# A change to a kernel

A Trainium2 kernel in raw Bass. Each change is traced through the code before it is run; then its result is given, and at the end why.

## The inputs

From the reference program:

~~~python
D_MODEL = 1024
BATCH = 1
SEQ = 512
DEPTH = 2
N_MIXERS = 2
N_A = (DEPTH + 1) // 2
N_B = DEPTH // 2
EPS = 1e-6
M_HEADS = 8
M_DV = D_MODEL // M_HEADS
M_DK = M_DV // 2
M_CHUNK = 128
GATE_CAP = 15.0
A_IN = 2 * M_HEADS * M_DK + 2 * D_MODEL + 2 * M_HEADS
G_CHUNK = 128
G_FFN = 4 * D_MODEL
G_HALF = G_FFN // 2
G_GROUP = 128
G_GROUPS = G_HALF // G_GROUP
FFN_HIDDEN = 4 * D_MODEL
DEPTH_2 = 1
Q_BLOCK = 128
H_A = 8
QK_NOPE = 128
QK_ROPE = 64
V_DIM = 128
Q_LORA = 256
KV_LORA = 128
ROPE_THETA = 10000.0
H_B = 16
KV_B = 4
GROUP = H_B // KV_B
HD_B = 64
WINDOW = 128
NUM_BUCKETS = 32
MAX_DISTANCE = 128
D_FF = 2816
CONV_W = 3
W_IN_SIZES = (Q_LORA, KV_LORA + QK_ROPE, H_B * HD_B, KV_B * HD_B, KV_B * HD_B, D_MODEL, D_MODEL)
W_IN_COLS = sum(W_IN_SIZES)
W_IN_SPLITS = tuple(int(s) for s in np.cumsum(W_IN_SIZES)[:-1])
_drawn_inputs = setup_inputs
def setup_inputs(seed=0):
    out = dict(first_inputs(seed))
    for name, value in second_inputs(seed + 1).items():
        if name != "x":
            out[name + "_2"] = value
    return out
def setup_inputs(seed=0):
    import zlib
    import numpy as np
    out = dict(_drawn_inputs(seed))
    spreads = {}
    factors = {'b_b_in': 7.853,
     'b_ln_g': 3.307,
     'b_ln_b': 8.0,
     'norm1_g_2': 5.248,
     'q_a_norm_g_2': 8.0,
     'kv_a_norm_g_2': 8.0,
     'sinks_2': 8.0,
     'conv_b_2': 19.99,
     'norm2_g_2': 7.882}
    for name, (base, spread) in spreads.items():
        noise = np.random.default_rng([zlib.crc32(name.encode()), seed]).standard_normal(out[name].shape)
        drawn = base * np.exp(spread * noise) if base else spread * noise
        out[name] = __import__('jax').numpy.asarray(drawn.astype(out[name].dtype))
    for name, factor in factors.items():
        out[name] = (out[name] * factor).astype(out[name].dtype)
    return out
~~~

## The kernel

This version passes the check below. Parts that the changes do not touch are left out, as marked.

~~~python
import math
from contextlib import ExitStack
import numpy as np
import concourse.bass as bass
from concourse import mybir
F32 = mybir.dt.float32
F32R = mybir.dt.float32r
I32 = mybir.dt.int32
ALU = mybir.AluOpType
ACT = mybir.ActivationFunctionType
AX = mybir.AxisListType.X
P = 128
S = 512
D = 1024
KB = D // P
NC = S // P
EPS = 1e-6
HID = 4 * D
# ... lines 19 to 23 left out
QL, KVL, ROPE = 256, 128, 64
# ... lines 25 to 35 left out
for rows in ROWS:
# ... lines 37 to 44 left out
CONV = [(0, 8), (8, 8), (16, 6)]
# ... lines 46 to 53 left out
BOUNDS = {"a_out": 0, "ffn0": 1, "b_out": 2, "ffn1": 3, "out2": 4}
G0 = {"ffn0": 0, "ffn1": HID // P}
GHI0 = {"ffn0": 0, "ffn1": HID // P}
HALF = S // 2
ADA_HEAD = 8
OTHER = {"W": "U", "U": "W"}
CONV_HOMES = []
for _, nb in CONV:
    n = nb // 2 + 2
    first = OTHER[CONV_HOMES[-1][-1]] if CONV_HOMES else "W"
# ... lines 64 to 85 left out
GATE_TILES = [(half, j) for j in range(4) for half in (1, 0)]
# ... lines 87 to 91 left out
def program(nc, A, out):
    ctx = ExitStack()
    with ctx:
# ... lines 95 to 114 left out
        def sem(name):
            if name not in sems:
                sems[name] = ctx.enter_context(nc.semaphore(name))
            return sems[name]
        X = at("x_res", "X", [P, NC, D])
        xT = at("x_turned", "X", [P, KB, S])
        h_hi = at("h_hi", "H", [P, KB, S], F32R)
        h_lo = at("h_lo", "H", [P, KB, S], F32R, 16384)
        g_hi = at("g_hi", "G", [P, KB, S], F32R)
        g_lo = at("g_lo", "G", [P, KB, S], F32R, 16384)
# ... lines 125 to 132 left out
        def pair_of(where, kc=KB):
# ... lines 134 to 137 left out
        ada_raw = at("ada_raw", "AD", [P, KB, 256])
# ... lines 139 to 153 left out
        ident, keep_neg, keep01, rot = (cst[:, i * P:(i + 1) * P] for i in range(4))
# ... lines 155 to 175 left out
        bank = [ctx.enter_context(nc.psum_tensor(f"bank{i}", [P, S], F32)) for i in range(8)]
# ... lines 177 to 183 left out
        block = ctx.enter_context(nc.Block())
# ... lines 185 to 290 left out
        def _(sp):
# ... lines 292 to 298 left out
            for i, rows in enumerate(ROWS):
                r = 0
                for name, n in rows:
                    names = "abcd"[:len(A[name].shape)]
                    src = A[name].rearrange(" ".join(names) + " -> (" + " ".join(names) + ")")
                    src = src.rearrange("(r p) -> r p", p=P)
                    r0 = P if (name, n) == ("conv_w_2", 4) else 0
                    sp.dma_start(rows_sb[i][r:r + n, :], src[r0:r0 + n, :]).then_inc(sem("rows_in"), 16)
# ... lines 307 to 310 left out
            def tile_in(slot, dst, src, t):
                sp.wait_ge(sem("split_done"), t - 1)
                sp.dma_start(dst, src).then_inc(sem(f"tile_in{slot}"), 16)
# ... lines 314 to 337 left out
            def t5_rows(i):
                rows = slice(8 * i, 8 * i + 8)
                sp.dma_start(t5_dram[:, rows], bandm[:].unsqueeze(1).broadcast_to([WH, 8, 512])).then_inc(sem("t5_out"), 16)
            def ffn(i, t0, with_t5=False):
                w1, w2 = A["ffn_w1"][i], A["ffn_w2"][i].rearrange("(g r) n -> r g n", r=D)
                def group(g, t5_tile=None):
# ... lines 344 to 347 left out
                    rows = w2[:, bass.ds(g, 1), :].rearrange("r g n -> r (g n)")
                    for j in range(4):
                        tile_in(j % 2, r3(j % 2), cols(rows, j * 256, 256), t0 + 8 * g + 4 + j)
# ... lines 351 to 370 left out
            ffn(0, T0["ffn0"], with_t5=True)
            sp.wait_ge(sem("ffn_g"), G0["ffn0"] + 4 + HID // P)
            gy_write(1)
            gy_read(1)
            n_tiles(A["b_w_in"][0], T0["b_in"], 4, 2 * D)
            sp.wait_ge(sem("h_ready0"), 8 * BOUNDS["ffn0"] + 2)
            sp.dma_start(bin_bc[:], row_bc(A["b_b_in"][:, 2 * D:4 * D])).then_inc(sem("bin_in"), 16)
            n_tiles(A["b_w_in"][0], T0["b_in"] + 4, 4, 2 * D + 1024)
            sp.wait_ge(sem("t5_out"), 16 * 16)
            for half in range(2):
                sp.wait_ge(sem(f"h_ready{half}"), 8 * BOUNDS["ffn0"] + 8)
# ... lines 382 to 395 left out
            sp.wait_ge(sem("ffn_g"), G0["ffn1"] + 4 + HID // P)
# ... lines 397 to 401 left out
            for half in range(2):
                sp.wait_ge(sem(f"h_ready{half}"), 8 * BOUNDS["ffn1"] + 8)
# ... lines 404 to 409 left out
            for i in range(2):
                src = cols(A["w_q_b_2"][0], i * 768, 768)
# ... lines 412 to 414 left out
            def gate_tile(g):
                half, j = GATE_TILES[g]
# ... lines 417 to 419 left out
            sp.wait_ge(sem("block_done"), N0["low"] + sum(LOW))
# ... lines 421 to 443 left out
            for b0, nb in CONV:
# ... lines 445 to 449 left out
                for j in range(4):
                    src = down[:, b0:b0 + nb, j * 256:j * 256 + 256]
# ... lines 452 to 460 left out
        def _(pe):
# ... lines 462 to 494 left out
            def ada_rows4(n, a):
                pe.wait_ge(sem("ada_summed"), a + 4)
                for g in range(4):
                    mm = pe.matmul(bank[4][32 * g:32 * g + 32, 0:256], ones[:, 0:32], acc4[g], start=True, stop=True)
                mm.then_inc(sem("ada_rows_mm"), 1)
            def ada_turn4(n):
                pe.wait_ge(sem("ada_rows"), n)
                for j in range(2):
                    mm = pe.matmul(bank[5][:, 4 * j:4 * j + 4], ada_row4[:, j * P:j * P + P], ident[:, 0:P:32],
                                   start=True, stop=True)
                mm.then_inc(sem("ada_mm"), 4)
            def ada_sums(i):
# ... lines 507 to 514 left out
                mm.then_inc(sem("ada_rows_mm"), 1)
# ... lines 516 to 544 left out
            def tok_pair(t, q, where, hi, lo, kc=KB, ready=None, groups=((0,), (1,), (2,), (3,)), before=None, after=None):
                pe.wait_ge(sem("split_done"), t + 2)
                both = pair_of(where, kc)
                for cs in groups:
                    for c in cs:
                        evacuated(c, q)
                    for k in range(kc):
                        if cs[0] == 0 and ready:
                            pe.wait_ge(ready[0], ready[1] + k + 1)
                        if before:
                            before(cs[0], k)
                        for c in cs:
                            tok_step(both, c, k, kc, hi, lo)
                    if after:
                        after(cs[-1])
            def tok_singles(t, q, hi, lo, ready, outer):
                for s in range(2):
                    pe.wait_ge(sem("split_done"), t + s + 1)
                    wh, wl = (x.rearrange("p (k n) -> p k n", k=KB) for x in slot("W", s))
                    def step(c, k):
                        h_c, l_c = hi[:, k, c * P:c * P + P], lo[:, k, c * P:c * P + P]
# ... lines 566 to 570 left out
                    if s == 0 and outer:
                        for c in range(NC):
                            evacuated(c, q)
                        for k in range(KB):
                            pe.wait_ge(ready, k + 1)
# ... lines 576 to 578 left out
                    for c in range(NC):
                        if s == 0:
                            evacuated(c, q)
                        for k in range(KB):
# ... lines 583 to 598 stand in the diff
                    if (c, k) == first_at:
                        if name == "a_out":
                            pe.wait_ge(sem("ada_added"), 1)
                        if name == "ffn0":
                            pe.wait_ge(sem("ada_added"), 2)
# ... lines 604 to 615 stand in the diff
                    hs = slice(half * HALF, half * HALF + HALF)
                    wh, wl = (w[:, k * 256 + b * P:k * 256 + b * P + P] for w in slot("W", s))
                    for j, (x, y) in enumerate([(wh, h_hi[:, k, hs]), (wh, h_lo[:, k, hs]), (wl, h_hi[:, k, hs])]):
                        mm = pe.matmul(bank[2 * s + b][:, hs], x, y, start=(k == 0 and j == 0), stop=(k == KB - 1 and j == 2))
                    if half and k == KB - 1:
                        mm.then_inc(sem("block_done"), 1)
                pe.wait_ge(sem("split_done"), t + 2)
# ... lines 623 to 632 stand in the diff
                        if k == 0 and m == 3:
                            evacuated(m, q)
                        step(0, m // 2, m % 2, k)
                for s in range(2):
                    for k in range(KB):
                        if s == 0 and k % 2 == 0:
                            pe.wait_ge(sem("h_ready1"), 8 * kb_ + k + 2)
                        for b in range(2):
                            step(1, s, b, k)
            def gate_step(t, b):
                if (t, b) == (2, 1):
                    pe.wait_ge(sem("gw_split"), 1)
                    for k in range(KB):
                        for j, (x, y) in enumerate([(gw_hi, h_hi), (gw_hi, h_lo), (gw_lo, h_hi)]):
                            mm = pe.matmul(bank[7][:], x[:, k], y[:, k], start=(k == j == 0), stop=(k == KB - 1 and j == 2))
                    mm.then_inc(sem("gates_mm"), 1)
                if t == 4:
                    for c in (2 * b, 2 * b + 1):
                        if b:
                            pe.wait_ge(sem("k_tok"), c - 1)
                        elif c:
# ... lines 654 to 657 left out
                        for pair in range(4):
                            mm = pe.transpose(bank[6 + c % 2][:, pair * P:pair * P + P], kT[:, pair, c * P:c * P + P], ident)
# ... lines 660 to 673 left out
            def o_steps(n_end):
                for n in range(gate_n[0], n_end):
                    i, k = n // KB, n % KB
                    t, b = 8 + i // 2, i % 2
                    s = t % 2
                    if k == 0:
                        if b == 0:
                            pe.wait_ge(sem("split_done"), t + 1)
                        if i:
                            evacuated((i - 1) % 4, 5 + (i - 1) // 4)
                    wh, wl = (w[s][:].rearrange("p (k n) -> p k n", k=KB)[:, k, b * P:b * P + P] for w in (w_hi, w_lo))
                    for j, (x, y) in enumerate([(wh, h_hi[:, k]), (wh, h_lo[:, k]), (wl, h_hi[:, k])]):
                        mm = pe.matmul(bank[6][:], x, y, start=(k == 0 and j == 0), stop=(k == KB - 1 and j == 2))
                    if k == KB - 1:
                        mm.then_inc(sem("block_done"), 1)
                gate_n[0] = n_end
# ... lines 690 to 699 left out
            def mixer():
# ... lines 701 to 739 left out
                def to_state(c):
# ... lines 741 to 745 left out
                        pe.matmul(bank[0][64 * (h % 2):64 * (h % 2) + 64, h // 2 * P:h // 2 * P + P], kw[:, h * DK:h * DK + DK],
                                  v_tok[:, c, h * P:h * P + P], start=True, stop=True)
                    for pair in range(4):
# ... lines 749 to 756 stand in the diff
                            pe.wait_ge(sem("m_gated"), 2 * c)
                        elif c or hg:
                            pe.wait_ge(sem("m_gated"), 2 * c + hg)
                        for j in range(4):
                            mm = pe.transpose(o[:, j * P:j * P + P], T[2 + hg][:, j * P:j * P + P], ident)
                        mm.then_inc(sem("m_turned"), 1)
# ... lines 763 to 768 stand in the diff
                    o_steps(12 + 16 * c)
                    from_state(c + 1)
                    o_steps(16 + 16 * c)
# ... lines 772 to 778 stand in the diff
                pe.wait_ge(sem("split_done"), T0["a_out"] + 1)
                for b in range(2):
                    evacuated(2 + b, N0["a_out"] // 4)
# ... lines 782 to 784 left out
                turn_hh(NC - 1)
            pe.wait_ge(sem("cst_in"), 16)
            pe.wait_ge(sem("x_in"), 16 * NC)
            for b in range(KB):
                if b >= 4:
                    pe.wait_ge(sem("x_copied"), b - 3)
                for c in range(NC):
                    mm = pe.transpose(bank[b % 4][:, c * P:c * P + P], x_tok[:, c, b * P:b * P + P], ident)
# ... lines 793 to 797 left out
            for i, rows in enumerate(ROWS):
                n = sum(k for _, k in rows)
                mm = pe.transpose(bank[4][:, c0:c0 + n], rows_sb[i][0:n, :], ident[0:n, 0:n])
# ... lines 801 to 830 left out
            for i in range(1, 4):
                for s in range(2):
                    tile(2 * i + s, s, i, h_hi, h_lo, tok=i in (2, 3), after_block=a_in_block,
# ... lines 834 to 848 left out
            tile(t0 + 1, 1, q0, g_hi, g_lo, tok=True, banks=(0, 1))
# ... lines 850 to 852 left out
            last_pair("a_out", t0 + 2, q0 + 1, "U", g_hi, g_lo)
            def ffn(name, first, ada):
                t0, q0 = T0[name], N0[name] // 4
                def group(g, ada=ada, last=False, after=None):
                    if after:
                        first_pair(after, t0, q0)
                    def ada_up(t, b):
# ... lines 860 to 878 stand in the diff
                group(3, last=True)
                last_pair(name, t0 + 30, q0 + 15, "U", g_hi, g_lo)
# ... lines 881 to 892 stand in the diff
            pe.wait_ge(sem("sgu_in"), 48)
            for j in range(4):
                for g in range(4 * j, 4 * j + 4):
                    mm = pe.transpose(bank[4 + j][:, (g % 4) * P:(g % 4) * P + P], ws_raw[:, g, :], ident)
                mm.then_inc(sem("ws_turned"), 1)
            for s in range(2):
                tile(t0 + 12 + s, s, q0 + 6, h_hi, h_lo)
# ... lines 900 to 911 left out
            for s in range(2):
                tile(t0 + 14 + s, s, q0 + 7, h_hi, h_lo, after_block=sgu)
            t0, q0 = T0["b_out"], N0["b_out"] // 4
            tok_singles(t0, q0, h_hi, h_lo, sem("sgu_split"), True)
            tok_pair(t0 + 2, q0 + 1, "U", h_hi, h_lo)
            tok_pair(t0 + 4, q0 + 2, "W", g_hi, g_lo, ready=(sem("sgu_split"), 8))
            last_pair("b_out", t0 + 6, q0 + 3, "U", g_hi, g_lo)
# ... lines 919 to 922 left out
                tile(t0 + 2 + s, s, q0 + 1, h_hi, h_lo, parts=slot("U", s))
# ... lines 924 to 933 left out
            tile(t0 + 6, 0, q0 + 3, h_hi, h_lo, parts=slot("U", 0))
            tile(t0 + 7, 1, q0 + 3, h_hi, h_lo, tok=True, parts=slot("U", 1))
# ... lines 936 to 947 left out
            def low(s, t, jobs, ready, ropes={}):
                nonlocal n
                pe.wait_ge(sem("split_done"), t + 1)
                pe.wait_ge(sem("lat_split"), ready)
                for a, (triples, kc) in enumerate(jobs):
                    for i in ropes.get(a, ()):
                        turn_rope(i)
                    evacuated(n % 4, n // 4)
                    for k in range(kc):
                        for j, (x, y) in enumerate(triples(k)):
                            mm = pe.matmul(bank[n % 4][:], x, y, start=(k == 0 and j == 0),
                                           stop=(k == kc - 1 and j == 2))
                    mm.then_inc(sem("block_done"), 1)
                    n += 1
# ... lines 962 to 1004 left out
            def gate_step_k(n):
# ... lines 1006 to 1008 left out
                if k == 0:
                    if b == 0:
                        pe.wait_ge(sem("split_done"), T0["gates"] + g + 1)
                    if i:
                        last = N0["gates"] + i - 1
                        pe.wait_ge(sem(f"evac{last % 4}"), last // 4 + 2)
# ... lines 1015 to 1080 left out
            for homes, (b0, nb) in zip(CONV_HOMES, CONV):
# ... lines 1082 to 1088 left out
                tok_pair(t0, q0, homes[-2], g_hi, g_lo, kc=nb, ready=(sem("conv_g"), b0 + 2), groups=((0, 1), (2,), (3,)))
# ... lines 1090 to 1092 left out
        def _(act):
# ... lines 1094 to 1101 left out
            def ada_in(a, layer, piece):
                act.wait_ge(sem("ada_summed"), a)
                act.dma_start(ada_raw[:], cols(A["ada_w"][layer], piece * 256, 256)).then_inc(sem("ada_in"), 16)
# ... lines 1105 to 1109 left out
            def ada_row_copy(n, n_turned):
                act.wait_ge(sem("ada_rows_mm"), n)
                act.wait_ge(sem("ada_mm"), n_turned)
                act.activation(ada_row4[:], bank[4][:, 0:256], ACT.Copy).then_inc(sem("ada_rows"), 1)
            def split(u, s, n, where):
                act.wait_ge(sem(f"tile_in{s}"), 16 * (u + 2))
                act.wait_ge(sem("block_done"), n)
                act.activation(slot(where, s)[0], raw[s][:], ACT.Copy).then_inc(sem("hi_done"), 1)
# ... lines 1118 to 1127 left out
            def x_square(name, q, c, part):
                if name in ("out2", "conv"):
                    act.wait_ge(sem(f"evac{c}"), q + part + 1)
                else:
                    act.wait_ge(sem("x_ready"), 8 * BOUNDS[name] + 2 * c + part + 1)
# ... lines 1133 to 1136 left out
            def boundary(name, u, q, gain, shift):
                kb_ = BOUNDS[name]
                two = name != "out2"
                def x_scale(c):
                    act.wait_ge(sem("x_pow"), NC * kb_ + c + 1)
# ... lines 1142 to 1149 stand in the diff
                        b = 2 * p + i
                        src = bank[4 + p][:, i * HALF:i * HALF + HALF]
                        if shift is None:
                            act.activation(h_full[:, b], src, ACT.Copy, scale=gain[:, b:b + 1])
                        else:
                            act.activation(h_full[:, b], src, ACT.Identity, scale=gain[:, b:b + 1],
                                           bias=mods[:, shift + b:shift + b + 1])
# ... lines 1157 to 1166 stand in the diff
                    for c in range(NC):
# ... lines 1168 to 1174 stand in the diff
                for part in range(2) if two else (1,):
                    x_square(name, q, 1, part)
                x_scale(1)
                if two:
                    y_square(name, q, 2, 1)
                    hi(0, 0)
                    for part in range(2):
                        x_square(name, q, 2, part)
                    hi(0, 1)
# ... lines 1184 to 1192 stand in the diff
                    x_scale(2)
                    hi(0, 0)
                    hi(0, 1)
                    sums(3)
                    x_scale(3)
                    hi(0, 2)
                    hi(0, 3)
                for p in range(4):
                    hi(1, p)
# ... lines 1202 to 1210 left out
            for i in range(4):
                act.wait_ge(sem("ada_rows_mm"), i + 1)
# ... lines 1213 to 1216 left out
                if i == 1:
                    ada_in(ADA_HEAD, 0, ADA_HEAD)
# ... lines 1219 to 1221 left out
            def a_in(i, kind, i0):
                for s in range(2):
                    q = i + i0
                    for b in range(2):
                        done(s, b, q)
                        src = bank[2 * s + b]
# ... lines 1228 to 1302 left out
            def pre_hi(b):
                act.wait_ge(sem("m_pre"), b + 1)
                act.activation(g_hi[:, b, 0:3 * P], hh_T[:, b, 0:3 * P], ACT.Copy).then_inc(sem("m_hi"), 1)
# ... lines 1306 to 1329 left out
            for hg in range(2):
                act.wait_ge(sem("m_gated"), 6 + hg + 1)
                act.activation(g_hi[:, hg:8:2, 3 * P:S], T[2 + hg][:].rearrange("p (h t) -> p h t", h=4), ACT.Copy)\
# ... lines 1333 to 1335 left out
            for i in range(2):
                split(u0, i, 4 * q0, "U")
                if i == 0:
                    ada_in(19, 0, 19)
# ... lines 1340 to 1342 left out
            def ffn(name, ada, gain, shift):
                u0, q0 = T0[name] // 2, N0[name] // 4
                def hidden(m, j, ready):
                    act.wait_ge(*ready)
# ... lines 1347 to 1350 left out
                    act.activation(g_hi[:, 2 * j + m % 2], T[m][:], ACT.Copy).then_inc(sem("ffn_ghi"), 1)
                def group(g, ada=ada, last=False, first=False):
                    if first and ada:
                        act.wait_ge(sem("h_ready1"), 8 * BOUNDS["a_out"] + 8)
                        ada_in(20, 0, 20)
                    for j in range(6 if last else 8):
                        s, q = j % 2, q0 + 4 * g + j // 2
                        if not first or j >= 2:
                            split(u0 + 4 * g + j // 2, s, 4 * q, "UW"[j // 2 % 2])
# ... lines 1360 to 1365 stand in the diff
                        if j < 4:
# ... lines 1367 to 1381 stand in the diff
                    group(g)
                group(3, last=True)
                boundary(name, u0 + 15, q0 + 15, gain, shift)
            ffn("ffn0", True, hcol[:, 2], 48)
# ... lines 1386 to 1408 left out
            def sgu_hi(g):
                act.wait_ge(sem("sgu_y"), g + 1)
                act.activation((h_hi if g < 8 else g_hi)[:, g % 8], u_T[:, g], ACT.Copy).then_inc(sem("sgu_hi"), 1)
# ... lines 1412 to 1434 left out
            for i in range(4):
# ... lines 1436 to 1438 left out
                for s in range(2):
                    if 0 < i < 3:
                        split(u0 + i, s, 4 * (q0 + i), "UWU"[i])
                    for b in range(2):
                        done(s, b, q0 + i)
                        m = 2 * s + b
                        src, scale = bank[m][:], 1.0
                        if i == 0:
                            rows = slice(0, 64 if m == 3 else P)
                            dst, src = [qlat[:, 0], qlat[:, 1], ckv[:, 0], krope[0:64, 0]][m], bank[m][rows, :]
# ... lines 1449 to 1454 left out
                        act.activation(dst, src, ACT.Copy, scale=scale).then_inc(sem(f"evac{m}"), 1)
# ... lines 1456 to 1542 left out
            at_ = 0
# ... lines 1544 to 1546 left out
            for gi, (b0, nb) in enumerate(CONV):
                for i in range(nb // 2):
# ... lines 1549 to 1552 left out
                    for s in range(2):
# ... lines 1554 to 1566 left out
                        else:
                            for b in range(2):
                                act.wait_ge(sem("conv_prod"), b0 + 2 * i + b + 1)
                                act.activation(g_hi[:, 2 * i + b], T[2 + b][:], ACT.Copy).then_inc(sem("conv_hi"), 1)
# ... lines 1571 to 1588 left out
        def _(dve):
# ... lines 1590 to 1594 left out
            def ada_sum(a, s, src, arrived, pieces=1):
                dve.wait_ge(*arrived)
                o = src[:, 0] if s is None else acc[:, s, :] if s < 2 else acc4[s - 2]
                for k in range(KB):
                    if k == 0:
                        i = dve.tensor_scalar(o, src[:, k], c_act[:, 0:1], None, ALU.mult)
                    else:
                        dve.drain()
                        i = dve.scalar_tensor_tensor(o, src[:, k], c_act[:, k:k + 1], o, ALU.mult, ALU.add)
                i.then_inc(sem("ada_summed"), pieces)
# ... lines 1605 to 1608 left out
            def ada_add4(a):
                dve.wait_ge(sem("ada_mm"), a + 4)
                dve.tensor_tensor(mods[:, bass.ds(2 * a, 8)].rearrange("p (g j) -> p g j", g=4),
                                  bank[5][:, 0:8].rearrange("p (j g) -> p g j", j=2),
                                  V[:, bass.ds(COL["ada_b"] + 2 * a, 8)].rearrange("p (g j) -> p g j", g=4), ALU.add)
            def ada(a, s):
                ada_sum(a, s, ada_raw, (sem("ada_in"), 16 * (a - ADA_HEAD + 1)))
# ... lines 1616 to 1631 left out
            def rest(u, s, where):
                hi, lo = slot(where, s)
                dve.wait_ge(sem("hi_done"), 2 * u + s + 3)
                dve.tensor_tensor(lo, raw[s][:], f32(hi), ALU.subtract).then_inc(sem("split_done"), 1)
# ... lines 1636 to 1645 left out
            def left_done(name, c):
                kb_ = BOUNDS[name]
                dve.wait_ge(sem("y_squared"), 8 * kb_ + c + 1)
                dve.wait_ge(sem("gy_in"), 16 * (kb_ + 1))
                dve.tensor_scalar(y_sq[:, c, 0:1], y_sq[:, c, 0:1], D * EPS, None, ALU.add)
                y_gate(c, 0)
            def x_var(kb_, c, wide=False):
                first, second = (c + 1, NC + c + 1) if wide else (2 * c + 1, 2 * c + 2)
                if not wide:
                    dve.wait_ge(sem("x_squared"), 8 * kb_ + first)
                    dve.tensor_scalar(x_sq2[:, c, 0:1], x_sq2[:, c, 0:1], D * EPS, None, ALU.add)
                dve.drain()
                dve.wait_ge(sem("x_squared"), 8 * kb_ + second)
                dve.tensor_scalar(var2[:, c, 1:2], x_sq2[:, c, 1:2], x_sq2[:, c, 0:1], 1.0 / D, ALU.add, ALU.mult)\
                   .then_inc(sem("x_var"), 1)
            def x_left(kb_, c):
                dve.wait_ge(sem("x_squared"), 8 * kb_ + c + 1)
                dve.tensor_scalar(x_sq2[:, c, 0:1], x_sq2[:, c, 0:1], D * EPS, None, ALU.add)
            def boundary(name, u, q, add):
                kb_ = BOUNDS[name]
# ... lines 1666 to 1671 left out
                def y_var(c):
                    dve.drain()
                    dve.wait_ge(sem("y_squared"), 8 * kb_ + NC + c + 1)
# ... lines 1675 to 1677 left out
                def x_add(c):
                    dve.drain()
                    dve.wait_ge(sem("y_pow"), NC * kb_ + c + 1)
# ... lines 1681 to 1686 left out
                def low(half, p):
                    dve.wait_ge(sem(f"hi_ready{half}"), 4 * kb_ + p + 1)
                    b = slice(2 * p, 2 * p + 2)
# ... lines 1690 to 1704 stand in the diff
                    else:
                        x_left(kb_, c)
# ... lines 1707 to 1713 stand in the diff
                    rest(u, 1, "W")
                    y_var(2)
                    x_add(2)
                else:
                    rest(u, 1, "W")
                    block(2)
                if two:
                    low(0, 0)
                    x_var(kb_, 2)
# ... lines 1723 to 1732 stand in the diff
                    y_end(3)
                    low(0, 1)
                    x_var(kb_, 3, True)
                    low(0, 2)
                    low(0, 3)
                for p in range(4):
                    low(1, p)
# ... lines 1740 to 1746 left out
            dve.sem_inc(sem("ffn_g"), 4)
# ... lines 1748 to 1769 left out
            for i in range(4):
# ... lines 1771 to 1778 left out
                if i == 2:
                    ada_sum(ADA_HEAD, 0, ada_raw, (sem("ada_in"), 16))
            dve.wait_ge(sem("hi_done"), 3)
            dve.wait_ge(sem("ada_rows_mm"), 2)
# ... lines 1783 to 1901 left out
            for c in range(NC):
# ... lines 1903 to 1952 left out
                if c == 0:
                    w_rest(4, 0)
                    ada_sum(16, 0, ada_raw, (sem("ada_in"), 16 * 9))
                if c == 1:
                    w_rest(4, 1)
                    ada_sum(17, 1, ada_raw, (sem("ada_in"), 16 * 10))
# ... lines 1959 to 1976 left out
            for i in range(2):
                ada_add(16 + i, i)
                if i:
                    rest(u0, i, "U")
                ada_sum(18 + i, i, ada_raw, (sem("ada_in"), 16 * (11 + i)))
# ... lines 1982 to 1985 left out
                if i == 0:
                    rest(u0, i, "U")
# ... lines 1988 to 1991 left out
            dve.drain().then_inc(sem("ada_added"), 1)
# ... lines 1993 to 1995 left out
            def ffn(name, with_ada):
                u0, q0 = T0[name] // 2, N0[name] // 4
                def g_rest(m, j, n_hi):
                    dve.wait_ge(sem("ffn_ghi"), n_hi)
                    y = 2 * j + m % 2
                    dve.tensor_tensor(g_lo[:, y], T[m][:], f32(g_hi[:, y]), ALU.subtract).then_inc(sem("ffn_g"), 1)
# ... lines 2002 to 2009 stand in the diff
                            for i in range(2):
# ... lines 2011 to 2020 stand in the diff
                                g_rest(2 * s + b, j, GHI0[name] + 8 * g + 2 * j + b + 1)
# ... lines 2022 to 2029 stand in the diff
                    y_gain(1, 0, 3, 40)
                    dve.drain().then_inc(sem("gy_col"), 1)
                with dve.Fori(1, 3) as g:
# ... lines 2033 to 2042 stand in the diff
            dve.drain().then_inc(sem("gy_col"), 2)
            u0, q0 = T0["b_in"] // 2, N0["b_in"] // 4
            dve.wait_ge(sem("bin_in"), 16)
# ... lines 2046 to 2063 left out
            def norm_v(c, in_between=lambda: None):
# ... lines 2065 to 2126 left out
            src = pos_f
            for part in PI_PARTS:
                dve.scalar_tensor_tensor(ang_r[:], ang_k[:], -part, src[:], ALU.mult, ALU.add)
                dve.drain()
                src = ang_r
# ... lines 2132 to 2148 left out
            for j in range(3):
                dve.wait_ge(sem("lat_hi"), j + 1)
                o, x, hi = [(qlat_lo[:, 0], qlat[:, 0], qlat_hi[:, 0]), (qlat_lo[:, 1], qlat[:, 1], qlat_hi[:, 1]),
                            (ckv_lo[:, 0], ckv[:, 0], ckv_hi[:, 0])][j]
                dve.tensor_tensor(o, x, f32(hi), ALU.subtract).then_inc(sem("lat_split"), 1)
            for s in range(2):
                dve.wait_ge(sem("hi_done"), T0["low"] + s + 1)
# ... lines 2156 to 2263 left out
            at_ = 0
# ... lines 2265 to 2267 left out
            for gi, (b0, nb) in enumerate(CONV):
# ... lines 2269 to 2293 left out
                last = gi == len(CONV) - 1
# ... lines 2295 to 2318 left out
        def _(pool):
# ... lines 2320 to 2322 left out
            def boundary(name):
                kb_ = BOUNDS.get(name, len(BOUNDS))
                for c in range(NC):
                    if name not in ("out2", "conv"):
                        pool.wait_ge(sem("y_var"), NC * kb_ + c + 1)
                        pool.tensor_tensor(r2[:, c, 0:1], var2[:, c, 0:1], neghalf[:, 0:1], ALU.pow).then_inc(sem("y_pow"), 1)
                    pool.wait_ge(sem("x_var"), NC * kb_ + c + 1)
# ... lines 2330 to 2352 left out
            def keys_split(g, swap):
                x, lo = (kbs[:, g], kbs_lo[:, g]) if swap else (kb[:, g], kb_lo[:, g])
                pool.tensor_copy(kb_hi[g][swap][:], x)
                pool.drain()
                pool.tensor_tensor(lo, x, f32(kb_hi[g][swap][:]), ALU.subtract).then_inc(sem("wa_k"), 1)
# ... lines 2358 to 2383 left out
def constants():
# ... lines 2385 to 2388 left out
    half = ROPE // 2
# ... lines 2390 to 2416 left out
~~~

## The check

Each version is built for the chip and then run in the instruction-level simulator with its race detector on. The run must end, and the outputs must be finite and agree with the reference within bounds. A version can fail by a data race, a semaphore race, a deadlock, NaN or inf, wrong values, a read of memory that it has not written, or a refusal by the build. The simulator fills memory that was never written with NaN and refuses most reads of bytes that still belong to an earlier tile.

## Change 1, to the kernel above

~~~diff
--- before.py
+++ after.py
@@ -583,16 +583,24 @@
                             if s == c == 0:
                                 pe.wait_ge(ready, k + 1)
                             step(c, k)
-            def turn_x(name, c):
+            def turn_x(name, c, pairs=range(4)):
                 kb_ = BOUNDS[name]
                 src = x_scaled if name == "out2" else Y
                 pe.wait_ge(sem("xs_ready"), NC * kb_ + c + 1)
-                for b in range(KB):
-                    if c >= 2 and b % 2 == 0:
-                        pe.wait_ge(sem("hi_ready0"), 4 * kb_ + b // 2 + 1)
-                    at_ = b % 2 * HALF + c % 2 * P
-                    mm = pe.transpose(bank[4 + b // 2][:, at_:at_ + P], src[:, c, b * P:b * P + P], ident)
-                mm.then_inc(sem("x_cols"), 1)
+                for p in pairs:
+                    if c >= 2:
+                        pe.wait_ge(sem("hi_ready0"), 4 * kb_ + p + 1)
+                    for i in range(2):
+                        at_, b = i * HALF + c % 2 * P, 2 * p + i
+                        mm = pe.transpose(bank[4 + p][:, at_:at_ + P], src[:, c, b * P:b * P + P], ident)
+                    mm.then_inc(sem("x_cols"), 1)
+            def turn_second(name, k):
+                if k == 5:
+                    turn_x(name, 2, (0, 1))
+                if k == 6:
+                    turn_x(name, 2, (2, 3))
+                if k == 7:
+                    turn_x(name, 3)
             def last_pair(name, t, q, where, hi, lo):
                 first_at, second_at = ((2, 0), (3, 0)) if name == "out2" else ((2, 5), (3, 3))
                 def before(c, k):
@@ -604,12 +612,7 @@
                         turn_x(name, 0)
                     if (c, k) == second_at:
                         turn_x(name, 1)
-                def after(c):
-                    if name == "ffn0" and c == 0:
-                        ada_rows4(11, 44)
-                    if name == "ffn0" and c == 1:
-                        ada_turn4(11)
-                tok_pair(t, q, where, hi, lo, before=before, after=after)
+                tok_pair(t, q, where, hi, lo, before=before)
             def first_pair(name, t, q):
                 kb_ = BOUNDS[name]
                 def step(half, s, b, k):
@@ -623,10 +626,7 @@
                 for m in range(3):
                     evacuated(m, q)
                 for k in range(KB):
-                    if k == 2:
-                        turn_x(name, 2)
-                    if k == 6:
-                        turn_x(name, 3)
+                    turn_second(name, k)
                     if k % 2 == 0:
                         pe.wait_ge(sem("h_ready0"), 8 * kb_ + k + 2)
                     for m in range(4):
@@ -749,8 +749,8 @@
                         mm = pe.matmul(bank[7][:, 224 + pair:225 + pair], kw[:, pair * P:pair * P + P], ones[:, 0:1],
                                        start=True, stop=True)
                     mm.then_inc(sem("m_kv"), 1)
-                def turn_hh(c):
-                    for hg in range(2):
+                def turn_hh(c, halves=(0, 1)):
+                    for hg in halves:
                         o = bank[0 if c == NC - 1 and hg else 1]
                         pe.wait_ge(sem("m_hh"), 2 * c + hg + 1)
                         if c == NC - 1:
@@ -763,6 +763,7 @@
                 scores(0)
                 o_steps(8)
                 to_state(0)
+                o_steps(10)
                 numerator(0)
                 for c in range(NC - 1):
                     scores(c + 1)
@@ -772,7 +773,9 @@
                     if c + 1 < NC - 1:
                         to_state(c + 1)
                     o_steps(20 + 16 * c)
-                    turn_hh(c)
+                    turn_hh(c, (0,))
+                    o_steps(22 + 16 * c)
+                    turn_hh(c, (1,))
                     o_steps(24 + 16 * c)
                     numerator(c + 1)
                 o_steps(8 * KB)
@@ -860,19 +863,20 @@
                         if b == 0:
                             ada_rows4(2 * g + 4, 16 + 8 * g)
                     for j in range(2 if after else 0, 4):
-                        rows = ada and j == 2 and not after
+                        rows = ada and j == 1 and not after
                         tile(t0 + 8 * g + j, j % 2, q0 + 4 * g + j // 2, h_hi, h_lo, after_block=ada_up if rows else None,
                              parts=slot("WU"[j // 2], j % 2))
                         if rows:
                             ada_turn4(2 * g + 4)
                     def ada_down(c):
-                        if ada and c == 0:
+                        if ada and c == 2:
                             ada_rows4(2 * g + 5, 20 + 8 * g)
-                        if ada and c == 1:
+                        if ada and c == 3:
                             ada_turn4(2 * g + 5)
-                    tok_pair(t0 + 8 * g + 4, q0 + 4 * g + 2, "W", g_hi, g_lo, ready=(sem("ffn_g"), G0[name] + 4 + 8 * g))
+                    tok_pair(t0 + 8 * g + 4, q0 + 4 * g + 2, "W", g_hi, g_lo, ready=(sem("ffn_g"), G0[name] + 4 + 8 * g),
+                             after=ada_down)
                     if not last:
-                        tok_pair(t0 + 8 * g + 6, q0 + 4 * g + 3, "U", g_hi, g_lo, after=ada_down)
+                        tok_pair(t0 + 8 * g + 6, q0 + 4 * g + 3, "U", g_hi, g_lo)
                 group(0, after=first)
                 with pe.Fori(1, 3) as g:
                     group(g)
@@ -881,12 +885,15 @@
             ffn("ffn0", "a_out", True)
             t0, q0 = T0["b_in"], N0["b_in"] // 4
             def v_first(c, k):
-                if c == 1 and k in (0, 6):
-                    turn_x("ffn0", 2 + k // 6)
-                if c % 2 == 0 and k % 2 == 0:
+                if c == 0:
+                    turn_second("ffn0", k)
+                if k % 2 == 0:
                     pe.wait_ge(sem(f"h_ready{c // 2}"), 8 * BOUNDS["ffn0"] + k + 2)
             for i in range(4):
-                tok_pair(t0 + 2 * i, q0 + i, "WU"[i % 2], h_hi, h_lo, before=None if i else v_first)
+                if i == 0:
+                    tok_pair(t0, q0, "W", h_hi, h_lo, groups=((0, 1), (2, 3)), before=v_first)
+                else:
+                    tok_pair(t0 + 2 * i, q0 + i, "WU"[i % 2], h_hi, h_lo)
             with pe.Fori(4, 6) as i:
                 for s in range(2):
                     tile(t0 + 2 * i + s, s, q0 + i, h_hi, h_lo)
@@ -1142,8 +1149,7 @@
                     o = Y if two else x_scaled
                     act.activation(o[:, c], X[:, c], ACT.Copy, scale=r2[:, c, 1:2]).then_inc(sem("xs_ready"), 1)
                 def hi(half, p):
-                    if p == 0:
-                        act.wait_ge(sem("x_cols"), NC * kb_ + 2 * half + 2)
+                    act.wait_ge(sem("x_cols"), 16 * kb_ + 8 * half + 4 + p + 1)
                     if half:
                         act.wait_ge(sem("h_ready0"), 8 * kb_ + 2 * p + 2)
                     for i in range(2):
@@ -1157,10 +1163,9 @@
                     act.drain()
                     act.activation(h_hi[:, 2 * p:2 * p + 2, half * HALF:half * HALF + HALF], h_full[:, 2 * p:2 * p + 2], ACT.Copy)\
                        .then_inc(sem(f"hi_ready{half}"), 1)
-                def sums(c, in_between=lambda: None):
+                def sums(c):
                     if two:
                         y_square(name, q, c, 1)
-                        in_between()
                     for part in range(2) if two else (1,):
                         x_square(name, q, c, part)
                 if not two:
@@ -1168,7 +1173,7 @@
                         x_square(name, q, c, 0)
                 for s in range(2):
                     split(u, s, 4 * q, "W")
-                sums(0, (lambda: ada_row_copy(11, 44)) if name == "ffn0" else lambda: None)
+                sums(0)
                 if two:
                     y_square(name, q, 1, 1)
                 x_scale(0)
@@ -1184,9 +1189,9 @@
                     x_scale(2)
                     y_square(name, q, 3, 1)
                     hi(0, 2)
+                    hi(0, 3)
                     for part in range(2):
                         x_square(name, q, 3, part)
-                    hi(0, 3)
                     x_scale(3)
                 else:
                     sums(2)
@@ -1360,6 +1365,8 @@
                         elif j == 0:
                             for i in range(2):
                                 split(u0, i, 4 * q, "U")
+                        if ada and j == 5:
+                            ada_row_copy(2 * g + 5, 20 + 8 * g)
                         if last and j >= 4:
                             for c in (2 * s, 2 * s + 1):
                                 y_square(name, q + 1, c, 0)
@@ -1367,15 +1374,13 @@
                             for b in range(2):
                                 act.wait_ge(sem("ffn_g"), G0[name] + 8 * g + 2 * j + b + 1)
                                 hidden(2 * s + b, j, (sem("block_done"), 4 * q + 2 * s + b + 1))
-                        if first and j < 2:
+                        if first and j == 0:
                             continue
-                        if ada and first and j < 5:
-                            ada_in(19 + j, 0, 19 + j)
-                        elif ada and (not last or j < 5):
-                            ada_in(19 + 8 * g + j, 1, 8 * g + j - 5)
-                        if ada and j == 5 and not last:
-                            ada_row_copy(2 * g + 5, 20 + 8 * g)
-                        if ada and j == 1:
+                        if ada and first and j < 4:
+                            ada_in(20 + j, 0, 20 + j)
+                        elif ada and (not last or j < 4):
+                            ada_in(20 + 8 * g + j, 1, 8 * g + j - 4)
+                        if ada and j == 0:
                             ada_row_copy(2 * g + 4, 16 + 8 * g)
                 group(0, first=True)
                 with act.Fori(1, 3) as g:
@@ -1690,15 +1695,11 @@
                     hs = slice(half * HALF, half * HALF + HALF)
                     dve.tensor_tensor(h_lo[:, b, hs], h_full[:, b], f32(h_hi[:, b, hs]), ALU.subtract)\
                        .then_inc(sem(f"h_ready{half}"), 2)
-                def block(c, before_add=lambda: None):
+                def block(c):
                     y_end(c)
                     if two:
-                        before_add()
                         y_var(c)
                         x_add(c)
-                def last_ada():
-                    ada_add4(44)
-                    dve.drain().then_inc(sem("ada_added"), 1)
                 for c in range(NC):
                     if two:
                         left_done(name, c)
@@ -1707,7 +1708,7 @@
                 rest(u, 0, "W")
                 block(0)
                 x_var(kb_, 0, not two)
-                block(1, last_ada if name == "ffn0" else lambda: None)
+                block(1)
                 x_var(kb_, 1, not two)
                 if two:
                     y_end(2)
@@ -1723,10 +1724,10 @@
                     y_end(3)
                     low(0, 1)
                     y_var(3)
+                    low(0, 2)
                     x_add(3)
-                    low(0, 2)
+                    low(0, 3)
                     x_var(kb_, 3)
-                    low(0, 3)
                 else:
                     x_var(kb_, 2, True)
                     low(0, 0)
@@ -2002,8 +2003,8 @@
                 def group(g, last=False, first=False):
                     for j in range(6 if last else 8):
                         s, q = j % 2, q0 + 4 * g + j // 2
-                        ada_now = with_ada and not (first and j < 2)
-                        rows_first = ada_now and (j == 2 and not first or j == 6)
+                        ada_now = with_ada and not (first and j == 0) and not (last and j == 5)
+                        rows_first = ada_now and (j == 1 and not first or j == 5)
                         if not first or j >= 2:
                             rest(u0 + 4 * g + j // 2, s, "UW"[j // 2 % 2])
                         elif j == 0:
@@ -2011,10 +2012,10 @@
                                 rest(u0, i, "U")
                         if ada_now:
                             if not rows_first:
-                                ada_sum(18 + 8 * g + j, 2 + (j - 2) % 4, ada_raw, (sem("ada_in"), 16 * (11 + 8 * g + j)))
-                            if j == 7:
+                                ada_sum(19 + 8 * g + j, 2 + (j - 1) % 4, ada_raw, (sem("ada_in"), 16 * (12 + 8 * g + j)))
+                            if j == 6:
                                 ada_add4(20 + 8 * g)
-                            if j == 3 and not first:
+                            if j == 2 and not first:
                                 ada_add4(16 + 8 * g)
                         for b in range(2):
                             if j < 4:
@@ -2022,8 +2023,8 @@
                             else:
                                 y_part(q, 2 * s + b, j // 2 - 2, not first)
                             if rows_first and b == 0:
-                                dve.wait_ge(sem("ada_rows_mm"), 2 * g + (4 if j == 2 else 5))
-                                ada_sum(18 + 8 * g + j, 2 + (j - 2) % 4, ada_raw, (sem("ada_in"), 16 * (11 + 8 * g + j)))
+                                dve.wait_ge(sem("ada_rows_mm"), 2 * g + (4 if j == 1 else 5))
+                                ada_sum(19 + 8 * g + j, 2 + (j - 1) % 4, ada_raw, (sem("ada_in"), 16 * (12 + 8 * g + j)))
                 group(0, first=True)
                 if with_ada:
                     dve.drain()
@@ -2033,10 +2034,12 @@
                     group(g)
                 group(3, last=True)
                 if with_ada:
+                    ada_add4(44)
+                    dve.drain()
                     h_gain(2, 1, 0, 48 + 8)
                     y_gain(2, 1, 1, 48 + 16)
                     h_gain(3, 1, 2, 48 + 32)
-                    dve.drain()
+                    dve.drain().then_inc(sem("ada_added"), 1)
                 boundary(name, u0 + 15, q0 + 15, True)
             ffn("ffn0", True)
             y_gain(3, 1, 3, 48 + 40)
~~~

### Trace

1. The hunks in order.
   - `turn_x` takes `pairs`; `x_cols` rises per pair (banks 4 to 7). `turn_second` is new.
   - `last_pair` loses its ada `after`. `first_pair` calls `turn_second` at k = 5, 6, 7.
   - `turn_hh` takes `halves`. `o_steps(10)` goes before `numerator(0)`, and `o_steps(22+16c)` goes between halves (banks 6, 1).
   - PE ffn: the rows move to tile j = 1, and `ada_down` moves to the first down pair at c = 2, 3 (banks 4, 5).
   - `v_first` changes and the groups become `((0, 1), (2, 3))`.
   - ACT: `hi` waits per pair; `sums` loses its callback; `hi(0, 3)` comes before `x_square(3)`; `ada_in` and `ada_row_copy` move one j earlier or more.
   - DVE: `block` loses its callback; `low(0, 2)` and `low(0, 3)` move up; the ada sums are renumbered; `ada_add4(44)` and `ada_added` move before `boundary`.

2. `x_cols` arithmetic. Each `turn_x` over four pairs adds 4, and chunk 2 adds 2 + 2, so a boundary adds 16. Chunk 0 gives 1..4, chunk 1 gives 5..8, chunk 2 gives 9..12 and chunk 3 gives 13..16. `hi(0, p)` waits for `16 * kb_ + 4 + p + 1` = 5 + p, which is chunk 1 pair p. `hi(1, p)` waits for 13 + p, which is chunk 3 pair p. For out2 the base is 64, four earlier boundaries of 16. Some callers for ffn1 and out2 are left out; the default `pairs=range(4)` keeps a full call at 4.

3. Can ACT read a bank that PE is writing? `hi(0, 0)` starts at count 5 and reads bank 4, while PE goes on to banks 5, 6 and 7. Chunk 2 writes bank 4 + p only after `hi_ready0` reaches `4 * kb_ + p + 1`, which is raised by the ACT copy after bank 4 + p was read. Chunk 3 writes the other 128 columns under the same wait, and `hi(1, p)` begins after that write. Matmul writes complete in issue order, as the Trainium skill's TensorE page states, so a count names its pair. Each bank is handed over by one of these two counts.

4. `h_hi` is written by `hi(0, 0)` while `last_pair` still runs. That pair reads g in ffn, and all readers of h precede `turn_x(name, 1)` on PE. `h_full` for half 1 still waits for `h_ready0` at `2 * p + 2`.

5. Boundary cycle test. DVE runs low(0,1), y_var(3), low(0,2), x_add(3), low(0,3), x_var(3). ACT runs x_scale(2), y_square(3), hi(0,2), hi(0,3), x_square(3), x_scale(3).
   - y_var(3) needs y_square(3), which precedes hi(0,2). low(0,2) needs hi(0,2). low(0,3) needs hi(0,3), which needs only `x_cols` 8.
   - x_square(3) needs x_add(3), which DVE reaches after low(0,2). x_var(3) needs x_square(3), and x_scale(3) follows through Pool.
   - PE at k = 4 needs low(0,2). At k = 5 it needs xs 3 and hi_ready0 1 and 2; at k = 6 hi_ready0 3 and 4, then low(0,3); at k = 7 xs 4. None of these waits on a later PE step. The scratch outputs of the squares are left out.

6. `v_first`: `before(cs[0], k)` gives c = 0 or 2. With c = 0 all second turns happen, and the `h_ready0` waits cover tokens 0 to 255, which are chunks 0 and 1. With c = 2, `h_ready1` covers chunks 2 and 3. Turn 3 ends at k = 7 of the first group, before any `h_ready1` wait.

7. Ada numbering, load side. ACT issues 20 first, then j = 1..3 gives 21..23 in layer 0, and j = 4..7 gives 24..27 with pieces 0..3. g = 1 starts at 28, piece 4. g = 3 with j < 4 gives 44..47, pieces 20..23. Sum side: `19 + 8 * g + j` gives 20..26 for j = 1..7, 27 at g = 1 j = 0, and 43..47 at g = 3 j = 0..4, with j = 5 excluded. The wait `16 * (12 + 8g + j)` is 16(a − 7), as in `ada`. `ada_raw` is reloaded only at `ada_summed` ≥ a.

8. Slots: `(j - 1) % 4` puts 20..23 in acc4 0..3, then 24, 25, 26 in 0..2, and 27 at j = 0 in slot 3. Rows 5 waits for 24 sums, and rows 6 for 28. Is acc4[0] overwritten too soon? Sum 24 sits at j = 5 after the wait `ada_rows_mm` ≥ 5; sum 28 at g = 1 j = 1 after ≥ 6. The other slots follow on DVE. The physical placement of acc4 is left out.

9. Down-side cycle at g = 0. PE after c = 2 needs sum 23, which DVE does at the start of j = 4; its load is issued at ACT j = 3, after sum 22. ACT at j = 5 waits for rows 5 and copies. PE after c = 3 turns. DVE at j = 5 takes bank 2, waits for rows 5 and sums 24, whose load came at ACT j = 4. At j = 6, `ada_add4(20)` waits for `ada_mm` 24. No edge runs backwards.

10. Up side at g = 1. ACT at j = 0 ends with `ada_row_copy(6, 24)`, which waits for PE after tile 1's block b = 0. That tile was split in the previous group; its bank 2 was evacuated by the earlier `y_part`; sum 27 is early in DVE j = 0, with its load from g = 0 j = 7. PE turns after tile 1, and `ada_add4(24)` at j = 2 waits for 28. This drains.

11. Banks 4 and 5 between ada rounds. Turn n waits for copy n, so rows n + 1 find bank 4 read. Could turn 6 overwrite bank 5 before `ada_add4(20)` reads it? Rows 6 need sum 27, later on DVE than that add, and DVE is strict FIFO with its output drained before a held next op. The same chain holds for add 24 and sum 31.

12. Last round: sum 47 is at g = 3 j = 4, rows 11 after c = 2, copy (11, 44) at j = 5, turn after c = 3 making `ada_mm` 48. DVE then adds, drains, forms the gains and raises `ada_added` to 2. PE waits for that 2 before `turn_x("ffn0", 0)` touches banks 4 to 7. The `last_ada` raise was removed, so the count stays 2. `h_gain(3, ..., 48 + 32)` reads mods 80..87, added at j = 2. `y_gain(1, 0, 3, 40)` reads 40..47, added at g = 0 j = 6 and drained.

13. Mixer. `o_steps(22 + 16c)` covers n = 20, 21, or 36, 37, or 52, 53: k = 4, 5 of a block, with no wait in it, and bank 6 while the turn uses bank 1 (or 0). The group in bank 6 stays whole.

14. `o_steps(10)` covers n = 8, 9: i = 1, k = 0 waits for `evacuated(0, 5)`, the evacuation of block 0. Could its evacuator be waiting for `numerator(0)`? Block 0 is raised by `o_steps(8)`, before `to_state(0)`. The lines that evacuate it are left out, so no printed line shows a cycle or rules it out.

15. Weighing: every count and bank handover printed here closes. The riskiest new access is the early `hi(0, p)` read of bank 4 + p, closed by `x_cols` at 5 + p and the matching `hi_ready0` wait. The open place is the earlier evacuation wait in `o_steps(10)`, which would be a deadlock if wrong. The forecast is a pass.

Verdict before the run: it passes the check (chance of passing: 83 in 100).

### Result

The version failed with a data race.

~~~text
RaceCondition: Single-core race (core 0)
WRITE(bin_bc_148) without proper synchronization with prior op READ(y_acc_55) which is PE instruction #3160, but this WRITE is only synchronized with PE instructions through #3159. The current op is SDMA packets on HWDGE queue of SP (qSPDynamicHW) engines 0,1,2,3,4,5,6,7,8,9,10,11,12,13,14,15 (#109 on engine 0).
Prior Instruction I-3940 :  PE Matmult out=[dt.float32@bank5_set+128:[[512, 128], [1, 128]]] in=[dt.float32@cst_sb_94_set:[[513, 128], [1, 128]], dt.float32@y_acc_55_set+1280:[[4096, 128], [1, 128]]] start_tensor_calc=True stop_tensor_calc=True is_transpose=True tile_size=(128, 128) tile_position=(0, 0) 
Current Instruction I-429 :  SP DMACopy wait:S[h_ready0]>=10 out=[dt.float32@bin_bc_148_set:[[2048, 128], [1, 2048]]] in=[dt.float32@in_b_b_in_set+2048:[[0, 128], [1, 2048]]] queue=qSPDynamicHW mode=Copy oob_is_err=True cce_op=AluOpType.bypass single_packet=False ant_dge_precooked=True  update:S[bin_in]+=16
Prior Instruction Traceback:
  File
~~~

## Trying a fix

The SP load of `bin_bc`, held only by `h_ready0` >= 10 (8 * 1 + 2), writes over bytes that PE still reads as `y_acc`. Offset 1280 is 1024 + 256, chunk 1 block 2, and bank5+128 is pair 1: the second pair of `turn_x("ffn0", 1)`. `low(0, 0)` makes that 10 after `hi(0, 0)`. Before the change `hi(0, 0)` waited for all of chunk 1; now `act.wait_ge(sem("x_cols"), 16 * kb_ + 8 * half + 4 + p + 1)` gives 21, pair 0 only. The load has to wait until pair 3 is turned. `low(0, 3)` follows `hi(0, 3)` and `x_cols` 24, so `h_ready0` 16 proves it. Mending the SP wait keeps the per-pair handover in `hi`. The other printed SP waits on `h_ready` already use + 8. The traceback is cut.

~~~diff
--- before.py
+++ after.py
@@ -374,5 +374,5 @@
             gy_read(1)
             n_tiles(A["b_w_in"][0], T0["b_in"], 4, 2 * D)
-            sp.wait_ge(sem("h_ready0"), 8 * BOUNDS["ffn0"] + 2)
+            sp.wait_ge(sem("h_ready0"), 8 * BOUNDS["ffn0"] + 8)
             sp.dma_start(bin_bc[:], row_bc(A["b_b_in"][:, 2 * D:4 * D])).then_inc(sem("bin_in"), 16)
             n_tiles(A["b_w_in"][0], T0["b_in"] + 4, 4, 2 * D + 1024)
~~~

Count 16 comes after `x_cols` 24, so every transpose of chunks 0 and 1 is finished before the load writes; `bin_bc` has 2048 columns, likely just those two chunks. `low(0, 3)` needs no tile that SP issues after this wait, and DVE asks for `bin_in` only after the boundary, so no cycle appears. What remains is a second fault in the later boundaries or in left-out scratch and aliases, which this race may have hidden. Chance of passing: 83 in 100.

The patched version passed the check.

The version patched by the try passed the check, which bears out the cause; it was not run on a chip. The patch cures the fault: `h_ready0` 16 stands behind `x_cols` 24. It gives up the overlap of the `bin_bc` load with `low(0, 1)` to `low(0, 3)`. Waiting on `x_cols` itself is another place, untested. That `bin_bc` covers two chunks rests on left-out lines. No run tested a hunk alone.

## Why change 1 failed

A write over a reused buffer must be ordered after the last read of the old bytes, whoever issues it. Before the change, `hi` at p == 0 waited for `NC * kb_ + 2 * half + 2`, here 6, so all sixteen transposes of chunks 0 and 1 stood behind the SP wait. The rule comes from the message and the code; the Trainium skill's overview likewise calls unsynced access to one memory a real hazard.

The trace in hindsight. No step visited SP's `sp.wait_ge(sem("h_ready0"), 8 * BOUNDS["ffn0"] + 2)`, although the change alters what that count means. Step 3 closed with "Each bank is handed over by one of these two counts". It followed the destination banks of the transposes and not the source, `src = x_scaled if name == "out2" else Y`. Steps 4 to 6 looked only at ACT, DVE, PE and Pool, and step 15 then claimed that every printed count closes.

The printed code held a warning. A DMA into `bin_bc` that reads an input row needs no boundary result, so its wait behind the first `h_ready0` step is likely there to free bytes. Step 2 had already found that `hi(0, p)` waits for 5 + p, counted from the boundary's base of `16 * kb_`, so `hi(0, 0)` stands behind pair 0 of chunk 1 and not behind the whole chunk. Joining the two shows what fell out of the guarantee.

Step 14 left the wait in `o_steps(10)` open as a possible deadlock; the patched version ran to its end with that line in place.

Step 1 also misstates one move: for g = 0 to 2, `ada_row_copy(2 * g + 5, 20 + 8 * g)` stays at j = 5 and only moves earlier within that trip.

To carry over. When a coarse wait is split into per-piece waits, list every waiter on any semaphore raised downstream, on all queues including DMA. For each waiter that then overwrites the source buffer's bytes, check that it is still ordered after their last read, by this wait or by another; the handover of the destination does not show that.
